# A change to a kernel

A Trainium2 kernel in raw Bass. Each change is traced through the code before it is run; then its result is given, and at the end why.

## The inputs

From the reference program:

~~~python
D_MODEL = 1024
BATCH = 1
SEQ = 512
DEPTH = 2
DEC_BATCH = 8
DEC_SEQ = 4
PAST_LEN = 256
PAGE_SIZE = 128
PLE_DIM = 256
GLA_HEADS = 4
GLA_DK = 64
GLA_DV = 128
GLA_RANK = 16
GLA_GATE_NORM = 16.0
MLSTM_HEADS = 4
MLSTM_DQK = 64
MLSTM_DV = 128
MLSTM_FGATE_BIAS = 3.0
DIFF_HEADS = 4
DIFF_DQK = 64
DIFF_DV = 2 * DIFF_DQK
ROT_DIM = DIFF_DQK // 4
ROPE_THETA = 500000.0
Q_BLOCK = 128
CHUNK = 64
D_FF = -(-8 * D_MODEL // (3 * 256)) * 256
EPS = 1e-6
N_BRANCH = 3
GLA_VW = GLA_HEADS * GLA_DV
MLSTM_VW = MLSTM_HEADS * MLSTM_DV
DIFF_VW = DIFF_HEADS * DIFF_DV
MIX_V = GLA_VW + MLSTM_VW + DIFF_VW
IN_SPLITS = (GLA_HEADS * GLA_DK, GLA_HEADS * GLA_DK, GLA_VW, GLA_VW, GLA_RANK,
             MLSTM_HEADS * MLSTM_DQK, MLSTM_HEADS * MLSTM_DQK, MLSTM_VW, MLSTM_VW, 2 * MLSTM_HEADS,
             2 * DIFF_HEADS * DIFF_DQK, 2 * DIFF_HEADS * DIFF_DQK, DIFF_VW)
D_IN = sum(IN_SPLITS)
kernel_name = 'hybrid_gla_mlstm_diffattn_decode_step'
~~~

The reference program's inputs, by name, type and shape:

~~~text
x_prompt: float32 [1, 512, 1024]
x_sample: float32 [8, 4, 1024]
cache_k: float32 [2, 20, 128, 8, 64]
cache_v: float32 [2, 20, 128, 4, 128]
state_gla: float32 [2, 8, 4, 64, 128]
state_mlstm_c: float32 [2, 8, 4, 64, 128]
state_mlstm_n: float32 [2, 8, 4, 64]
state_mlstm_m: float32 [2, 8, 4]
page_table: int32 [8, 2]
p_prompt: float32 [2, 1, 512, 256]
p_sample: float32 [2, 8, 4, 256]
g_mix: float32 [2, 1024]
w_in: float32 [2, 1024, 4632]
w_gla_gk: float32 [2, 16, 256]
b_gla_gk: float32 [2, 256]
g_gla_norm: float32 [2, 128]
b_mlstm_if: float32 [2, 8]
g_mlstm_norm: float32 [2, 128]
diff_lambda: float32 [2, 4, 64]
g_diff_norm: float32 [2, 128]
w_branch: float32 [2, 1536, 1024]
w_gate: float32 [2, 1024, 3072]
w_out: float32 [2, 1024, 1024]
g_ffn: float32 [2, 1024]
w_ffn_gate: float32 [2, 1024, 2816]
w_ffn_up: float32 [2, 1024, 2816]
w_ffn_down: float32 [2, 2816, 1024]
g_ple: float32 [2, 1024]
w_ple_gate: float32 [2, 1024, 1024]
w_ple_proj: float32 [2, 256, 1024]
g_final: float32 [1024]
~~~

## The kernel

This version passes the check below. Parts that the changes do not touch are left out, as marked.

~~~python
from contextlib import ExitStack
import concourse.bass as bass
from concourse import mybir
F32 = mybir.dt.float32
F32R = mybir.dt.float32r
I32 = mybir.dt.int32
ALU = mybir.AluOpType
ACT = mybir.ActivationFunctionType
AX = mybir.AxisListType
P = 128
D = 1024
KD = D // P
SEQ, DEC_BATCH, DEC_SEQ = 512, 8, 4
NS = DEC_BATCH * DEC_SEQ
T = SEQ + NS
HALF = T // 2
PT = SEQ // P
TILES = [P] * PT + [NS]
DEPTH = 2
PAGE, PAGES = 128, 2
HEADS, DK, DV = 4, 64, 128
# ... lines 22 to 30 left out
COL_GLA, COL_LR, COL_ML, COL_IF, COL_DF = 0, 1536, 1552, 3088, 3096
RAW, SPLIT = 4, 2
KMAX = 8
DOWN_K = [(0, 6), (6, 6), (12, 5), (17, 5)]
class Steps:
    def __init__(self, eng, sem):
        self.eng, self.sem, self.n = eng, sem, 0
    def __call__(self, ins):
        ins.then_inc(self.sem, 1)
        self.n = self.n + 1
        self.eng.wait_ge(self.sem, self.n)
class Between:
    def __init__(self, piece, total):
        self.piece, self.total, self.n = piece, total, 0
# ... lines 45 to 52 left out
        self.layer = 0
# ... lines 54 to 81 left out
def halves(ap):
    return ap.rearrange("p (h n) -> p h n", h=2)
def program(nc, a, c, o):
    ctx = ExitStack()
    with ctx:
# ... lines 87 to 94 left out
            def put(self, name, shape, dt=F32):
                n = 4
                for s in shape[1:]:
                    n *= s
                n = (n + 31) // 32 * 32
                assert self.used + n <= self.size, (name, self.used + n, self.size)
                t = nc.alloc_sbuf_tensor_at(name, shape, dt, offset=self.at + self.used)
                self.used += n
                return t
            def again(self, skip=0):
                return Area(self.at + skip, self.size - skip)
# ... lines 106 to 118 left out
        BLK = T * 4
        fixed = area(10624)
        identR = fixed.put("identR", [P, P], F32R)
        ones = fixed.put("ones", [P, P])
# ... lines 123 to 138 left out
        gains = Alternate([fixed.put(f"gains{i}", [P, 3, KD]) for i in range(2)])
# ... lines 140 to 151 left out
        rB = area(BLK).put("rB", [P, T])
# ... lines 153 to 159 left out
        a_A, a_B, a_MG = (area(8 * BLK) for _ in range(3))
# ... lines 161 to 165 left out
        xH, xL = put2("xH", xs, [P, KD, T], F32R), put2("xL", xs, [P, KD, T], F32R, KD * BLK)
# ... lines 167 to 169 left out
        tail = Area(a_VM.at, a_VM.size + a_T.size)
# ... lines 171 to 180 left out
        A = a_A.again().put("A", [P, 8, T])
# ... lines 182 to 192 left out
        sq0 = a_MG.again().put("sq0", [P, 3, T])
# ... lines 194 to 242 left out
        t = a_MG.again()
# ... lines 244 to 249 left out
        t = tail.again()
# ... lines 251 to 253 left out
        hidH, hidL = put2("hidH", hid_area, [P, KF, T], F32R), put2("hidL", hid_area, [P, KF, T], F32R, KF * BLK)
        t = tail.again(4 * BLK)
        sq2 = t.put("sq2", [P, 3, T])
        e_g = tail.again(6 * BLK).put("e_g", [P, 2, T])
# ... lines 258 to 263 stand in the diff
        G = ctx.enter_context(nc.psum_tensor("G", [P, 2, 2, 512], F32))
        M = ctx.enter_context(nc.psum_tensor("M", [P, 4, 512], F32))
        def out2(slot):
            return G[:, slot, :, 0:HALF]
        M01 = M[:, 0:2, 0:HALF]
        M23 = M[:, 2:4, 0:HALF]
        class Semaphores:
            pass
        s, sems = Semaphores(), []
        def signals(names):
            new = [ctx.enter_context(nc.semaphore(n)) for n in names.split()]
# ... lines 275 to 280 stand in the diff
        s.rreset_in, s.trig_in = signals("rreset_in trig_in")
        s.gst_in, s.mst_in, s.ptok_in = signals("gst_in mst_in ptok_in")
        s.gstore, s.mstore, s.kstore = signals("gstore mstore kstore")
        s.vstore, s.spilled, s.h_back, s.h_back2 = signals("vstore spilled h_back h_back2")
        s.w_in0, s.w_in1, s.w_in2 = signals("w_in0 w_in1 w_in2")
        s.w_in3, s.wh_split, s.wl_split = signals("w_in3 wh_split wl_split")
        s.chunk_done, s.out_taken = signals("chunk_done out_taken")
        s.xh_ready, s.xl_ready, s.sq_ready = signals("xh_ready xl_ready sq_ready")
        s.sq_used, s.stat_ps, s.r_ready = signals("sq_used stat_ps r_ready")
# ... lines 290 to 304 left out
        s.rsign_ps, s.io_in2 = signals("rsign_ps io_in2")
# ... lines 306 to 318 left out
        s.w_in = [s.w_in0, s.w_in1, s.w_in2, s.w_in3]
        s.page = [s.page0, s.page1, s.page2, s.page3]
        s.vpage = [s.vpage0, s.vpage1, s.vpage2, s.vpage3]
        def past(sem):
            return now.layer * per_layer[sem.num]
        per_layer = {x.num: PER_LAYER[x.name] for x in sems if x.name in PER_LAYER}
        CONSTS = 15
# ... lines 326 to 334 stand in the diff
            for dst, src in ((ones, "ones"), (epsc, "epsc"),
                             (gmask, "gmask"), (smask, "smask"), (sbig, "sbig"), (sneg, "sneg"), (sel, "sel"),
                             (selp, "selp"), (seqm, "seqm"), (sign, "sign")):
# ... lines 338 to 385 stand in the diff
                                   ("merge0", 12, 16), ("merge1", 12, 16), ("merge2", 12, 16), ("out", 8, 8),
                                   ("ffn", 2 * KF, 2 * KF), ("down", 4 * KD, KD), ("ple", 10, 16)):
            CHUNK[name], OUT[name] = cc, oo
            cc, oo = cc + chunks, oo + outs
        CHUNK, OUT = Numbers(CHUNK, cc), Numbers(OUT, oo)
        TOK = {"gv": 0, "kd": 5, "mv": 10, "mk": 15, "dv": 20, "dk": 25, "page": 30}
        def load_chunk(sp, n, view, src):
            if n >= RAW:
                sp.wait_ge(s.wl_split, n - (RAW - 1))
            sp.dma_start(view(raw[n % RAW]), src).then_inc(s.w_in[n % RAW], 16)
        def high_chunk(act, n, kb=KD):
            act.wait_ge(s.w_in[n % RAW], w_count(n, 0, 4))
            if n >= SPLIT:
                act.wait_ge(s.chunk_done, n - (SPLIT - 1))
            act.activation(wH[n % SPLIT][:, 0:kb, :], raw[n % RAW][:, 0:kb, :], ACT.Copy).then_inc(s.wh_split, 1)
        def low_chunk(pool, n, kb=KD):
            pool.wait_ge(s.wh_split, n + 1)
            for part in (slice(0, kb // 2), slice(kb // 2, kb)):
                turned = pool.tensor_tensor(wL[n % SPLIT][:, part, :], raw[n % RAW][:, part, :],
                                            wH[n % SPLIT][:, part, :].bitcast(F32), ALU.subtract)
            turned.then_inc(s.wl_split, 1)
        def both_loop(pool, name, count=12, per=4):
            base = CHUNK[name]
            with pool.Fori(0, count // per) as i:
                for j in range(per):
                    n = base + j
                    pool.wait_ge(s.w_in[n % RAW], w_count(n, i, per))
                    pool.wait_ge(s.chunk_done, n + per * i - (SPLIT - 1))
                    for k in (0, KD // 2):
                        half = slice(k, k + KD // 2)
# ... lines 416 to 419 left out
                    for k in (0, KD // 2):
                        half = slice(k, k + KD // 2)
                        turned = pool.tensor_tensor(wL[n % SPLIT][:, half, :], raw[n % RAW][:, half, :],
                                                    wH[n % SPLIT][:, half, :].bitcast(F32), ALU.subtract)
                    turned.then_inc(s.wl_split, 1)
# ... lines 425 to 429 left out
        def load_loop(sp, name, count, kb, source, per=4, first=0):
            base = CHUNK[name]
            def turn(i, start):
                for j in range(per):
                    n = base + j + per * i
                    if start + j >= RAW:
                        sp.wait_ge(s.wl_split, n - (RAW - 1))
                    k = kb(j)
                    sp.dma_start(raw[(base + j) % RAW][:, 0:k, :], source(i, j)).then_inc(s.w_in[(base + j) % RAW], 16)
            with sp.Fori(first, count // per) as i:
                turn(i, RAW)
        def high_loop(act, name, count, per=4):
# ... lines 442 to 444 left out
            with act.Fori(1, count // per) as i:
                for j in range(per):
                    n = base + j
                    act.wait_ge(s.w_in[n % RAW], w_count(n, i, per))
                    act.wait_ge(s.chunk_done, n + per * i - (SPLIT - 1))
                    act.activation(wH[n % SPLIT][:, :, :], raw[n % RAW][:, :, :], ACT.Copy).then_inc(s.wh_split, 1)
        def low_loop(pool, name, count, kb, per=4, first=0):
            base = CHUNK[name]
            with pool.Fori(first, count // per) as i:
                for j in range(per):
                    n = base + j
                    pool.wait_ge(s.wh_split, n + 1 + per * i)
                    pool.tensor_tensor(wL[n % SPLIT][:, 0:kb(j), :], raw[n % RAW][:, 0:kb(j), :],
                                       wH[n % SPLIT][:, 0:kb(j), :].bitcast(F32), ALU.subtract).then_inc(s.wl_split, 1)
        def blocks_product(pe, n, slot, hi, lo, blocks, start, stop):
            for at, (wk, xk) in enumerate(blocks):
                for w, x in ((wH, hi), (wH, lo), (wL, hi)):
                    for half in range(2):
                        mm = pe.matmul(G[:, slot, half, 0:HALF], w[n % SPLIT][:, wk, :],
                                       x[:, xk, half * HALF:(half + 1) * HALF],
                                       start=(start and at == 0 and w is wH and x is hi),
                                       stop=(stop and at == len(blocks) - 1 and w is wL))
            return mm
        def panel_chunk(pe, n, out, hi, lo, i=0, per=0, before=None):
            pe.wait_ge(s.wl_split, n + 1 + per * i)
            if out >= 2 or per:
                pe.wait_ge(s.out_taken, out - 1 + per * i)
            blocks = [(k, k) for k in range(KD)]
            if before is None:
                mm = blocks_product(pe, n, out % 2, hi, lo, blocks, True, True)
            else:
                for k in range(KD):
                    before(k)
                    mm = blocks_product(pe, n, out % 2, hi, lo, blocks[k:k + 1], k == 0, k == KD - 1)
            mm.then_inc(s.chunk_done, 1)
        def panel_piece(pe, name, at):
            j, part = at // 4, at % 4
            n, out = CHUNK[name] + j, OUT[name] + j
            if part == 0:
                pe.wait_ge(s.wl_split, n + 1)
                pe.wait_ge(s.out_taken, out - 1)
            mm = blocks_product(pe, n, out % 2, xH, xL, [(2 * part, 2 * part), (2 * part + 1, 2 * part + 1)],
                                part == 0, part == 3)
            if part == 3:
                mm.then_inc(s.chunk_done, 1)
        def panel_loop(pe, name, count, hi, lo, first=0, per=4):
            base, out = CHUNK[name], OUT[name]
            for j in range(first, per if first else 0):
                panel_chunk(pe, base + j, out + j, hi, lo)
            with pe.Fori(1 if first else 0, count // per) as i:
                for j in range(per):
                    panel_chunk(pe, base + j, out + j, hi, lo, i, per)
        def x_high(act, n, k, sq, gain, h_ready=None):
            if h_ready is not None:
                act.wait_ge(h_ready, past(h_ready) + k + 1)
            act.activation(xH[:, k, :], h[:, k, :], ACT.Copy, scale=gain[:, k:k + 1]).then_inc(s.xh_ready, 1)
            if k >= 3:
                act.wait_ge(s.sq_used, past(s.sq_used) + (KD - 1) * n + k - 2)
            act.activation(sq[:, k % 2 if k else 2, :], h[:, k, :], ACT.Square).then_inc(s.sq_ready, 1)
        def add_square(eng, n, k, sq):
            eng.wait_ge(s.sq_ready, past(s.sq_ready) + KD * n + k + 1)
            if k > 1:
                eng.wait_ge(s.sq_used, past(s.sq_used) + (KD - 1) * n + k - 1)
            eng.tensor_tensor(sq[:, 2, :], sq[:, 2, :], sq[:, k % 2, :], ALU.add).then_inc(s.sq_used, 1)
        def x_low(dve, n, k, gain):
            dve.wait_ge(s.xh_ready, past(s.xh_ready) + KD * n + k + 1)
            dve.scalar_tensor_tensor(out=xL[:, k, :], in0=h[:, k, :], scalar=gain[:, k:k + 1],
                                     in1=xH[:, k, :].bitcast(F32), op0=ALU.mult,
                                     op1=ALU.subtract).then_inc(s.xl_ready, 1)
        def norm_factor(act, step, n):
# ... lines 515 to 524 stand in the diff
        def to_tokens_pe(pe, first, blocks, fill=None):
            for i, n in enumerate(TILES):
                if fill is not None and i >= 2:
                    fill(1)
                if first + i >= 2:
                    pe.wait_ge(s.tok_copied, past(s.tok_copied) + first + i - 1)
                for m, src in enumerate(blocks):
                    mm = pe.transpose(M[0:n, 2 + (first + i) % 2, m * P:(m + 1) * P], src[:, i * P:i * P + n], ident[:, :])
                mm.then_inc(s.tok_ps, 1)
        def to_tokens_act(act, first, dst, cols, shape=None):
            for i, n in enumerate(TILES):
                act.wait_ge(s.tok_ps, past(s.tok_ps) + first + i + 1)
                src = M[0:n, 2 + (first + i) % 2, 0:cols]
                if shape:
                    src = src.rearrange("p (h v) -> p h v", h=shape)
                act.activation(dst(i, n), src, ACT.Copy).then_inc(s.tok_copied, 1)
# ... lines 541 to 551 left out
        def branch_squares(act, b):
            for hd in range(HEADS):
                act.activation(rO[b][:, hd, :], oraw[b][:, hd, :], ACT.Square).then_inc(s.bn_sq, 1)
        def branch_factors(act, b):
# ... lines 556 to 559 left out
            for q, pair in enumerate((slice(0, 2), slice(2, 4))):
                act.wait_ge(s.bn_ln, past(s.bn_ln) + b * HEADS + 2 * (q + 1))
                act.activation(rO[b][:, pair, :], rO[b][:, pair, :], ACT.Exp, scale=-0.5).then_inc(s.bn_r, 1)
        PAIRS = (slice(0, 2), slice(2, 4))
        def branch_high(act, b, q):
            act.wait_ge(s.bn_o, past(s.bn_o) + 2 * b + q + 1)
            act.activation(oH[b][:, PAIRS[q], :], oraw[b][:, PAIRS[q], :], ACT.Copy).then_inc(s.bn_h, 1)
# ... lines 567 to 577 left out
        def branch2_high(act, q, cols):
            act.wait_ge(s.bn_o, past(s.bn_o) + 4 + q + 1)
            act.activation(oH[2][:, ALL[q], cols], oraw[2][:, ALL[q], cols], ACT.Copy).then_inc(s.bn_h, 1)
        def branch2_scaled(dve, q, cols):
            dve.wait_ge(s.bn_r, past(s.bn_r) + 4 + q + 1)
            dve.scalar_tensor_tensor(out=oraw[2][:, ALL[q], cols], in0=oraw[2][:, ALL[q], cols], scalar=ghead[:, 2:3],
                                     in1=rO[2][:, ALL[q], cols], op0=ALU.mult, op1=ALU.mult).then_inc(s.bn_o, 1)
# ... lines 585 to 591 left out
        def branch_low(dve, step, b, q):
            dve.wait_ge(s.bn_o, past(s.bn_o) + 2 * b + q + 1)
            dve.wait_ge(s.bn_h, past(s.bn_h) + 2 * b + q + 1)
            step(dve.tensor_tensor(oL[b][:, PAIRS[q], :], oraw[b][:, PAIRS[q], :], oH[b][:, PAIRS[q], :].bitcast(F32),
                                   ALU.subtract))
            if q:
                dve.sem_inc(s.bn_l, 1)
        def take(dve, out, dst):
            dve.wait_ge(s.chunk_done, out - OUT["gla"] + CHUNK["gla"] + 1)
            dve.tensor_tensor(halves(dst), out2(out % 2), halves(rB[:, :]), ALU.mult).then_inc(s.out_taken, 1)
# ... lines 602 to 611 left out
        lo64 = [slice(0, DK), slice(DK, P)]
        def engines_of(layer):
            def at(x):
                return x[layer:layer + 1]
            last = layer == DEPTH - 1
            def layer_sp(sp):
# ... lines 618 to 630 stand in the diff
                for j in range(2):
                    sp.dma_start(bif[32 + 32 * j:32 + 32 * j + HEADS, :],
                                 at(a["b_mlstm_if"])[:, HEADS * j:HEADS * (j + 1)].rearrange("o p -> p o")).then_inc(s.par_in, 16)
                sp.dma_start(wgk[:, :], at(a["w_gla_gk"]).rearrange("o r e -> (o r) e")).then_inc(s.par_in, 16)
                sp.dma_start(lamv[:, :, :], at(a["diff_lambda"]).partition_broadcast(P).rearrange("p o r d -> p (o r) d")
                             ).then_inc(s.par_in, 16)
                sp.dma_start(lamc[:, :], at(c["lamc"]).rearrange("o p n -> (o p) n")).then_inc(s.par_in, 16)
                sp.dma_start(m_in[:, :], at(a["state_mlstm_m"]).rearrange("o b h -> h (o b)")).then_inc(s.par_in, 16)
                load_loop(sp, "gla", 12, lambda j: KD, lambda i, j: win[:, :, bass.ds(COL_GLA + 4 * P * i + P * j, P)], first=1)
                n = CHUNK["small"]
                sp.wait_ge(s.wl_split, n - (RAW - 1))
# ... lines 642 to 648 stand in the diff
                sp.dma_start(g_reset[:, :], c["greset"]).then_inc(s.greset_in, 16)
                sp.dma_start(r_reset[:, :], c["rreset"]).then_inc(s.rreset_in, 16)
                for q in range(2):
                    sp.dma_start(g_Sin[lo64[q], :, :, :], at(a["state_gla"])[:, :, q:HEADS:2].rearrange(
                        "o b p d v -> d (o b) p v")).then_inc(s.gst_in, 16)
                load_loop(sp, "ml", 12, lambda j: KD, lambda i, j: win[:, :, bass.ds(COL_ML + 4 * P * i + P * j, P)])
                load_df = Between(lambda j: load_chunk(sp, CHUNK["df"] + j, lambda r: r[:, :, :],
                                                       win[:, :, COL_DF + P * j:COL_DF + P * (j + 1)]), 12)
# ... lines 657 to 804 left out
            def gla_act(act, step):
# ... lines 806 to 812 left out
                for m in range(2):
                    act.wait_ge(s.g_b_ready, past(s.g_b_ready) + m + 1)
                    act.activation(g_E[:, m, :], g_b[:, m, :], ACT.Exp, scale=1.0 / 16).then_inc(s.g_e, 1)
                act.wait_ge(s.g_v_ready, past(s.g_v_ready) + 1)
                act.wait_ge(s.g_e, past(s.g_e) + 2)
                act.activation(g_b[:, :, :], g_b[:, :, :], ACT.Exp, scale=-1.0 / 16).then_inc(s.g_e, 1)
                act.activation(g_v[:, :, :], g_v[:, :, :], ACT.Exp, scale=1.0 / 16).then_inc(s.g_e, 1)
# ... lines 820 to 824 left out
                act.activation(A[:, 4:8, :], A[:, 4:8, :], ACT.Silu).then_inc(s.bn_gate, 1)
                for i in range(PT):
                    act.wait_ge(s.g_o_ps, past(s.g_o_ps) + i + 1)
                    act.activation(oraw[0][:, :, i * P:(i + 1) * P], M[:, 1, :].rearrange("p (h t) -> p h t", h=HEADS),
                                   ACT.Copy).then_inc(s.g_o, 1)
                act.wait_ge(s.g_o_ps, past(s.g_o_ps) + PT + 1)
                act.activation(oraw[0][:, :, SEQ:T], M[:, 1, 0:HEADS * NS].rearrange("p (h t) -> p h t", h=HEADS),
                               ACT.Copy).then_inc(s.g_o, 1)
# ... lines 833 to 836 left out
                step(act.activation(r_es[:, :], r_m[:, SEQ:T], ACT.Exp, scale=-1.0))
                act.activation(r_en, r_m[:, :], ACT.Exp, scale=-1.0).then_inc(s.ml_ex, 1)
                to_tokens_act(act, TOK["mv"], lambda i, n: mv[0:n, i, :, 0:DV], HEADS * DV, HEADS)
                to_tokens_act(act, TOK["mk"], lambda i, n: m_kT[0:n, i, :, :], HEADS * DK, HEADS)
                branch_squares(act, 0)
            def gla_dve(dve, step):
                def ml_out(n):
                    if n == 0:
# ... lines 845 to 851 stand in the diff
                for at_row, rows in ((0, RANK), (32, HEADS), (64, HEADS)):
                    ins = dve.tensor_tensor(halves(small[at_row:at_row + rows, :]), ps[at_row:at_row + rows],
                                            halves(rB[at_row:at_row + rows, :]), ALU.mult)
                    if at_row < 64:
                        step(ins)
                ins.then_inc(s.out_taken, 1)
                lambda_late(dve, step)
                for m, bank in enumerate((M01, M23)):
                    dve.wait_ge(s.gz_abs, past(s.gz_abs) + m + 1)
                    step(dve.tensor_scalar(halves(g_E[:, m, :]), bank, bgk[:, m:m + 1], 0.0, ALU.add, ALU.min))
# ... lines 862 to 865 left out
                step(dve.tensor_tensor(g_E[:, :, :], g_E[:, :, :], g_v[:, :, :], ALU.subtract))
                dve.wait_ge(s.greset_in, past(s.greset_in) + 16)
                for m in range(2):
                    dve.tensor_tensor_scan(g_b[:, m, :], g_reset[:, :], g_E[:, m, :], 0.0, ALU.mult,
                                           ALU.add).then_inc(s.g_b_ready, 1)
# ... lines 871 to 888 left out
                dve.tensor_tensor(A[:, 2:4, :], A[:, 2:4, :], g_v[:, :, :], ALU.mult).then_inc(s.g_kd, 1)
# ... lines 890 to 928 left out
                def masked(i):
# ... lines 930 to 932 left out
                    dve.tensor_tensor(g_A[:, i % 2, :, :],
                                      M[:, 0, :].rearrange("p (h t) -> p h t", h=HEADS),
                                      gmask[:, :].unsqueeze(1).to_broadcast([P, HEADS, P]), ALU.mult).then_inc(s.g_at, 1)
                masked(0)
                for n in range(NCH):
# ... lines 938 to 950 left out
                    dve.scalar_tensor_tensor(out=g_S[:, n, 1, :], in0=g_S[:, n - 1, 1, :], scalar=g_dec[:, 1, n:n + 1],
                                             in1=ps[:, 1, :], op0=ALU.mult, op1=ALU.add).then_inc(s.g_s, 1)
# ... lines 953 to 966 left out
                dve.tensor_tensor(g_As[:, :, :], M[0:NS, 0, 0:HEADS * NS].rearrange("p (h t) -> p h t", h=HEADS),
                                  smask[:, :].unsqueeze(1).to_broadcast([NS, HEADS, NS]), ALU.mult).then_inc(s.g_at, 1)
# ... lines 969 to 971 left out
                for b in range(DEC_BATCH):
# ... lines 973 to 977 left out
                    dve.scalar_tensor_tensor(out=g_Sin[:, b, 1, :], in0=g_Sin[:, b, 1, :], scalar=g_dec[:, 1, n:n + 1],
                                             in1=ps[:, 1, :], op0=ALU.mult, op1=ALU.add).then_inc(s.g_s, 1)
# ... lines 980 to 985 left out
            def gla_pe(pe, fill, fill_next):
                pe.wait_ge(s.out_taken, OUT["gla"] + 12)
                to_tokens_pe(pe, TOK["gv"], [gvf[:, m, :] for m in range(4)])
                pe.wait_ge(s.out_taken, OUT["small"] + 1)
# ... lines 990 to 1070 left out
                pe.wait_ge(s.out_taken, OUT["ml"] + 12)
# ... lines 1072 to 1074 left out
            def mlstm_act(act, step):
                act.wait_ge(s.out_taken, OUT["ml"] + 2)
                for q in range(2):
                    act.activation(m_qz[lo64[q], q:HEADS:2, :], B[lo64[q], 0:2, :], ACT.Copy).then_inc(s.ml_qz, 1)
# ... lines 1079 to 1081 left out
                for i, n in enumerate(TILES):
# ... lines 1083 to 1089 left out
                    if i:
                        act.wait_ge(s.ml_t_ps, past(s.ml_t_ps) + i)
                        act.activation(oraw[1][:, :, (i - 1) * P:i * P], M[:, 2, :].rearrange("p (h t) -> p h t", h=HEADS),
                                       ACT.Copy).then_inc(s.ml_o, 1)
# ... lines 1094 to 1096 left out
            def mlstm_dve(dve, step):
                def df_out(n):
# ... lines 1099 to 1104 left out
                    dve.wait_ge(s.chunk_done, CHUNK["df"] + n + 1)
# ... lines 1106 to 1108 left out
                    dve.sem_inc(s.out_taken, 1)
# ... lines 1110 to 1126 left out
                for bank, j0, j1 in ((0, 0, 2), (1, 2, 3)):
                    cols = M[:, bank, 0:20 * (j1 - j0)].rearrange("p (j i k) -> p j i k", j=j1 - j0, i=5)
# ... lines 1129 to 1133 left out
                for p in range(2):
# ... lines 1135 to 1141 left out
                    dve.tensor_copy(m_dec[:, p, 4:12], ps[:, 1, SEQ + DEC_SEQ - 1 - HALF:HALF:DEC_SEQ]).then_inc(s.ml_wi, 1)
# ... lines 1143 to 1333 left out
            def attention_act(act, step, gates):
# ... lines 1335 to 1412 left out
                act.activation(rO[2][:, :, SEQ:T], M[:, 0, 0:HEADS * NS].rearrange("p (h t) -> p h t", h=HEADS), ACT.Ln,
                               scale=1.0 / DV, bias=epsc[:, 0:1]).then_inc(s.bn_ln, 1)
# ... lines 1415 to 1498 left out
            def attention_pe(pe, fill):
# ... lines 1500 to 1574 left out
                for g in range(2):
# ... lines 1576 to 1625 left out
                    pe.transpose(M[:, 1, 3 * P:4 * P], d_o[:, :], ident[:, :]).then_inc(s.sp_tok, 1)
# ... lines 1627 to 1631 left out
            def gate_sigmoid(act, b, m):
                act.wait_ge(s.u_lin, past(s.u_lin) + KD * b + m + 1)
                act.activation(u_g[:, m % 2, :], u_g[:, m % 2, :], ACT.Tanh, scale=0.5).then_inc(s.u_sig, 1)
            def merge_output(dve, step, b, at):
# ... lines 1636 to 1638 left out
                if kind < 2:
                    if at == 0 and b == 0:
                        dve.wait_ge(s.tok_copied, past(s.tok_copied) + TOK["dv"] + 5)
                    dve.wait_ge(s.chunk_done, n + kind + 1)
                    if done >= 2:
                        dve.wait_ge(s.u_mul, past(s.u_mul) + done - 1)
                    dve.tensor_tensor(halves(u), out2(out % 2), halves(rB[:, :]), ALU.mult).then_inc(s.u_lin, 1)
                    dve.wait_ge(s.u_lin, past(s.u_lin) + done + 1)
                    dve.sem_inc(s.out_taken, 1)
# ... lines 1648 to 1651 left out
                else:
                    dve.wait_ge(s.chunk_done, n + 3)
                if b == 0:
                    step(dve.scalar_tensor_tensor(out=halves(MG[:, m, :]), in0=halves(u), scalar=1.0, in1=out2(out % 2),
                                                  op0=ALU.add, op1=ALU.mult))
                    dve.sem_inc(s.out_taken, 1)
                    dve.sem_inc(s.u_mul, 1)
                else:
                    step(dve.scalar_tensor_tensor(out=halves(u), in0=halves(u), scalar=1.0, in1=out2(out % 2),
                                                  op0=ALU.add, op1=ALU.mult))
                    dve.sem_inc(s.out_taken, 1)
                    dve.tensor_tensor(MG[:, m, :], MG[:, m, :], u, ALU.add).then_inc(s.mg_ready, 1)
                    dve.wait_ge(s.mg_ready, past(s.mg_ready) + KD * (b - 1) + m + 1)
                    dve.sem_inc(s.u_mul, 1)
            def merge_piece(pe, b, at):
# ... lines 1667 to 1669 left out
                if part == 0:
                    pe.wait_ge(s.wl_split, n + 1)
# ... lines 1672 to 1682 left out
                if begin:
                    pe.wait_ge(s.out_taken, out - 1)
                mm = blocks_product(pe, n, out % 2, hi, lo, blocks, begin, end)
                if end:
                    mm.then_inc(s.first_done if kind == 2 and o == 0 else s.chunk_done, 1)
            def merged_high(act, m):
                if m == 0:
                    act.wait_ge(s.chunk_done, CHUNK["merge2"])
                act.wait_ge(s.mg_ready, past(s.mg_ready) + KD + m + 1)
                act.activation(mH[:, m, :], MG[:, m, :], ACT.Copy, scale=0.5).then_inc(s.mh_ready, 1)
            def merged_low(dve, m):
                if m == 0:
                    dve.wait_ge(s.chunk_done, CHUNK["merge2"])
                dve.wait_ge(s.mh_ready, past(s.mh_ready) + m + 1)
                dve.scalar_tensor_tensor(out=mL[:, m, :], in0=MG[:, m, :], scalar=0.5, in1=mH[:, m, :].bitcast(F32),
                                         op0=ALU.mult, op1=ALU.subtract).then_inc(s.ml_split, 1)
            def add_to_h(dve, n, name, sem, gain, sq, per=1, last=lambda: None):
                if n == 1:
                    dve.wait_ge(s.h_back, past(s.h_back) + 16)
                for m in range(KD):
                    if n == 1 and m == KD // 2:
                        dve.wait_ge(s.h_back2, past(s.h_back2) + 16)
                    dve.wait_ge(s.chunk_done, CHUNK[name] + per * (m + 1))
                    dve.tensor_tensor(halves(h[:, m, :]), out2((OUT[name] + m) % 2), halves(h[:, m, :]), ALU.add).then_inc(sem, 1)
                    dve.wait_ge(sem, past(sem) + m + 1)
                    dve.sem_inc(s.out_taken, 1)
# ... lines 1709 to 1726 left out
            def embed_act(act):
                act.wait_ge(s.p_copied, past(s.p_copied) + 1)
                act.wait_ge(s.kstore, past(s.kstore) + 16 * 5)
                act.activation(pH[:, :, :], p_raw[:, :, :], ACT.Copy).then_inc(s.ph_ready, 1)
            def embed_dve(dve, step):
# ... lines 1732 to 1737 left out
                dve.tensor_tensor(pL[:, :, :], p_raw[:, :, :], pH[:, :, :].bitcast(F32), ALU.subtract).then_inc(s.pl_ready, 1)
            def ffn_act(act):
                base = CHUNK["ffn"]
                def high(j, i):
                    n = base + j
                    act.wait_ge(s.w_in[n % RAW], w_count(n, i, 4))
                    act.wait_ge(s.chunk_done, n + 4 * i - (SPLIT - 1))
                    act.activation(wH[n % SPLIT][:, :, :], raw[n % RAW][:, :, :], ACT.Copy).then_inc(s.wh_split, 1)
# ... lines 1746 to 1748 left out
                def hidden(u, at):
                    act.wait_ge(s.f_hid, past(s.f_hid) + at + 1)
                    blk = hidH[:, at:at + 1, :] if isinstance(at, int) else hidH[:, bass.ds(at, 1), :]
                    act.activation(blk.rearrange("p o n -> p (o n)"), f_u[:, u, :], ACT.Copy).then_inc(s.fh_ready, 1)
# ... lines 1753 to 1768 left out
            def ffn_dve(dve):
                base, out = CHUNK["ffn"], OUT["ffn"]
                def unit(u, at):
                    dve.wait_ge(s.chunk_done, base + 2 * at + 1)
                    dve.tensor_tensor(halves(f_g[:, u, :]), out2(out % 2), halves(rB[:, :]), ALU.mult).then_inc(s.f_lin, 1)
                    dve.wait_ge(s.f_lin, past(s.f_lin) + at + 1)
                    dve.sem_inc(s.out_taken, 1)
                    dve.wait_ge(s.chunk_done, base + 2 * at + 2)
                    dve.tensor_tensor(halves(f_u[:, u, :]), out2((out + 1) % 2), halves(rB[:, :]), ALU.mult
                                      ).then_inc(s.out_taken, 1)
                    dve.wait_ge(s.out_taken, out + 2 * at + 2)
                    dve.wait_ge(s.f_silu, past(s.f_silu) + at + 1)
                    dve.tensor_tensor(f_u[:, u, :], f_u[:, u, :], f_g[:, u, :], ALU.mult).then_inc(s.f_hid, 1)
                def low(u, at):
# ... lines 1783 to 1785 left out
                    dve.tensor_tensor(lo.rearrange("p o n -> p (o n)"), f_u[:, u, :],
                                      hi.rearrange("p o n -> p (o n)").bitcast(F32), ALU.subtract).then_inc(s.fl_ready, 1)
# ... lines 1788 to 1797 left out
            def ple_act(act):
                base = CHUNK["ple"]
                for at in range(2, 2 + KD + 2):
# ... lines 1801 to 1805 left out
                    if m >= 0:
# ... lines 1807 to 1813 left out
                        else:
                            if m == 0:
                                act.wait_ge(s.gain_in, past(s.gain_in) + 2 * 16 * 3)
                            now.next(lambda: x_high(act, 0, m, sq0, gains[:, 0, :]))
            def proj_output(dve, m):
                dve.wait_ge(s.proj_done, past(s.proj_done) + m + 1)
                dve.tensor_copy(halves(e_p[:, m, :]), out2((OUT["ple"] + m) % 2)).then_inc(s.proj_taken, 1)
                dve.wait_ge(s.proj_taken, past(s.proj_taken) + m + 1)
                dve.sem_inc(s.out_taken, 1)
            def ple_dve(dve, step):
                out = OUT["ple"]
                for m in range(KD):
                    dve.wait_ge(s.chunk_done, CHUNK["ple"] + 2 + m + 1)
                    if m >= 2:
                        dve.wait_ge(s.e_mul, past(s.e_mul) + m - 1)
                    dve.tensor_tensor(halves(e_g[:, m % 2, :]), out2((out + m) % 2), halves(rB[:, :]), ALU.mult).then_inc(s.e_lin, 1)
                    dve.wait_ge(s.e_lin, past(s.e_lin) + m + 1)
                    dve.sem_inc(s.out_taken, 1)
# ... lines 1832 to 1836 left out
                    dve.tensor_tensor(h[:, m, :], h[:, m, :], e_p[:, m, :], ALU.add).then_inc(s.h_ple, 1)
                if not last:
                    now.next(lambda: x_low(dve, 0, KD - 1, gains[:, 0, :]))
            def proj_pe(pe):
                for q in range(2):
                    n = CHUNK["ple"] + q
                    pe.wait_ge(s.wl_split, n + 1)
                    for o_at in range(4):
                        out = OUT["ple"] + 4 * q + o_at
                        pe.wait_ge(s.out_taken, out - 1)
# ... lines 1847 to 1849 left out
                    pe.sem_inc(s.chunk_done, 1)
            def down_pe(pe):
                def output(m, i, per):
                    for j, (k0, kb) in enumerate(DOWN_K):
                        n = CHUNK["down"] + 4 * m + j
                        pe.wait_ge(s.wl_split, n + 1 + 4 * per * i)
                        if per == 0 and m == 0:
                            pe.wait_ge(s.fl_ready, past(s.fl_ready) + k0 + kb)
                        if j == 0:
                            pe.wait_ge(s.out_taken, OUT["down"] + m - 1 + per * i)
                        mm = blocks_product(pe, n, (OUT["down"] + m) % 2, hidH, hidL, [(k, k0 + k) for k in range(kb)],
                                            j == 0, j == 3)
                        mm.then_inc(s.chunk_done, 1)
# ... lines 1863 to 1879 left out
            def layer_act(act, step):
# ... lines 1881 to 1899 left out
                act.wait_ge(s.wl_split, CHUNK["out"])
# ... lines 1901 to 1906 left out
                for m in range(KD):
                    if m < KD - SPLIT:
                        high_chunk(act, CHUNK["out"] + SPLIT + m)
                    else:
                        high_chunk(act, CHUNK["ffn"] + m - (KD - SPLIT))
                    x_high(act, 1, m, sq1, gains[:, 1, :], s.h_mix)
                high_chunk(act, CHUNK["ffn"] + 2)
                norm_factor(act, step, 1)
                ffn_act(act)
                for n in range(SPLIT, 4 * KD + SPLIT):
                    if n < 4 * KD:
                        high_chunk(act, CHUNK["down"] + n, DOWN_K[n % 4][1])
                    else:
                        high_chunk(act, CHUNK["ple"] + n - 4 * KD)
                    if n % 4 == 1 and n > SPLIT:
                        x_high(act, 2, n // 4 - 1, sq2, gains[:, 2, :], s.h_ffn)
                for n in range(2, 4):
                    high_chunk(act, CHUNK["ple"] + n)
                norm_factor(act, step, 2)
                ple_act(act)
            def layer_pe(pe):
                def stats_between(k):
                    if k == 2:
# ... lines 1930 to 1940 stand in the diff
                gla_pe(pe, Between(lambda n: panel_piece(pe, "ml", n), 48), fill_df)
                mlstm_pe(pe, fill_df)
                fill = Between(lambda n: merge_piece(pe, n // 48, n % 48), 3 * 48)
                attention_pe(pe, fill)
                embed_pe(pe)
                fill.rest()
                panel_chunk(pe, CHUNK["out"], OUT["out"], mH, mL, before=lambda k: pe.wait_ge(s.ml_split, past(s.ml_split) + k + 1))
                for m in range(1, KD):
                    panel_chunk(pe, CHUNK["out"] + m, OUT["out"] + m, mH, mL)
                panel_chunk(pe, CHUNK["ffn"], OUT["ffn"], xH, xL, before=x_there(pe, 1))
                stats(pe, 1, sq1)
                panel_chunk(pe, CHUNK["ffn"] + 1, OUT["ffn"] + 1, xH, xL)
                panel_loop(pe, "ffn", 2 * KF, xH, xL, 2)
# ... lines 1954 to 1956 left out
                stats(pe, 2, sq2)
                for m in range(KD):
                    panel_chunk(pe, CHUNK["ple"] + 2 + m, OUT["ple"] + KD + m, xH, xL, before=x_there(pe, 2) if m == 0 else None)
# ... lines 1960 to 1991 left out
        def final_act(act):
            for i, n in ((0, P), (PT, NS)):
                cols = slice(0, PT) if n == P else slice(PT, PT + 1)
                act.wait_ge(s.stat_ps, past(s.stat_ps) + 1)
                act.activation(y_r[0:n, cols], G[0:n, 1, 0, cols], ACT.Ln, scale=1.0 / D, bias=epsc[0:n, 0:1]).then_inc(s.y_ln, 1)
            for i, n in ((0, P), (PT, NS)):
                cols = slice(0, PT) if n == P else slice(PT, PT + 1)
                act.wait_ge(s.y_ln, 2)
                act.activation(y_r[0:n, cols], y_r[0:n, cols], ACT.Exp, scale=-0.5).then_inc(s.r_ready, 1)
            act.wait_ge(s.r_ready, past(s.r_ready) + 2)
            for at, i in enumerate(Y_ORDER):
                n = TILES[i]
                act.wait_ge(s.y_ps, at + 1)
                act.activation(io_tok[0:n, i, 0:512], y_bank(i, 0)[0:n, :], ACT.Copy, scale=y_r[0:n, i:i + 1]).then_inc(s.y_act, 1)
# ... lines 2006 to 2012 left out
        def final_square(act, k):
            if k >= 3:
                act.wait_ge(s.sq_used, past(s.sq_used) + k - 2)
            act.activation(sq0[:, k % 2 if k else 2, :], h[:, k, :], ACT.Square).then_inc(s.sq_ready, 1)
            act.activation(y_f[:, k, :], h[:, k, :], ACT.Copy, scale=gfin[:, k:k + 1]).then_inc(s.y_ready, 1)
# ... lines 2018 to 2024 left out
        def final_pe(pe):
            pe.wait_ge(s.out_taken, OUT["gla"])
# ... lines 2027 to 2030 left out
            pe.wait_ge(s.sq_used, past(s.sq_used) + KD - 1)
# ... lines 2032 to 2040 left out
        def final_sp(sp):
            for at, i in enumerate(Y_ORDER):
# ... lines 2043 to 2046 left out
                sp.dma_start(dst, io_tok[0:n, i, :]).then_inc(s.io_out, 16)
# ... lines 2048 to 2101 left out
def constants():
# ... lines 2103 to 2120 left out
    half = DK // 8
# ... lines 2122 to 2162 left out
~~~

## The check

Each version is built for the chip and then run in the instruction-level simulator with its race detector on. The run must end, and the outputs must be finite and agree with the reference within bounds. A version can fail by a data race, a semaphore race, a deadlock, NaN or inf, wrong values, a read of memory that it has not written, or a refusal by the build. The simulator fills memory that was never written with NaN and refuses most reads of bytes that still belong to an earlier tile.

## Change 1, to the kernel above

~~~diff
--- before.py
+++ after.py
@@ -258,6 +258,8 @@
         e_p = a_A.again().put("e_p", [P, KD, T])
         ident = identR[:, :].bitcast(F32)
         consts_in = tail.again().put("consts_in", [P, 4, P])
+        gain_rows = tail.again(4 * P * 4).put("gain_rows", [3 * KD, P])
+        sq_start = a_MG.again().put("sq_start", [P, KD, T])
         io_tok = Area(a_A.at, 2 * 8 * BLK).put("io_tok", [P, 5, D])
         y_f = x_first.again().put("y_f", [P, KD, T])
         spill = o["spill"]
@@ -275,6 +277,7 @@
             sems.extend(new)
             return new
         s.const_in, s.io_in, s.io_turned, s.io_copied, s.io_out = signals("const_in io_in io_turned io_copied io_out")
+        s.io_in3, s.io_in4, s.gain_turned, s.gain_ready = signals("io_in3 io_in4 gain_turned gain_ready")
         s.mask_in, s.mask_ready = signals("mask_in mask_ready")
         s.y_ready, s.y_ps, s.y_ln, s.y_act, s.y_dve = signals("y_ready y_ps y_ln y_act y_dve")
         s.gain_in, s.par_in, s.greset_in = signals("gain_in par_in greset_in")
@@ -326,9 +329,21 @@
         def start_sp(sp):
             sp.dma_start(consts_in[:, 0, :], c["ident"]).then_inc(s.mask_in, 16)
             prompt = a["x_prompt"].rearrange("a (i p) d -> p (a i) d", p=P)
-            sp.dma_start(io_tok[:, 0:PT, 0:D // 2], prompt[:, :, 0:D // 2]).then_inc(s.io_in, 16)
+            win = a["w_in"][0:1].rearrange("o (k p) e -> p (o k) e", p=P)
+            def quarter(q, landed):
+                cols = slice(q * D // 4, (q + 1) * D // 4)
+                sp.dma_start(io_tok[:, 0:PT, cols], prompt[:, :, cols]).then_inc(landed, 16)
+            def chunk(j):
+                load_chunk(sp, CHUNK["gla"] + j, lambda r: r[:, :, :], win[:, :, COL_GLA + P * j:COL_GLA + P * (j + 1)])
+            quarter(0, s.io_in)
             sp.dma_start(io_tok[0:NS, PT, :], a["x_sample"].rearrange("b t d -> (b t) d")).then_inc(s.io_in, 16)
-            sp.dma_start(io_tok[:, 0:PT, D // 2:D], prompt[:, :, D // 2:D]).then_inc(s.io_in2, 16)
+            chunk(0)
+            quarter(1, s.io_in2)
+            quarter(2, s.io_in3)
+            chunk(1)
+            quarter(3, s.io_in4)
+            chunk(2)
+            chunk(3)
         def consts_sp(sp):
             for j, src in enumerate(("big", "neg", "rot")):
                 sp.dma_start(consts_in[:, 1 + j, :], c[src]).then_inc(s.const_in, 16)
@@ -338,48 +353,91 @@
                 sp.dma_start(dst[:], c[src]).then_inc(s.const_in, 16)
             sp.dma_start(gfin[:, :], a["g_final"].rearrange("(k p) -> p k", p=P)).then_inc(s.const_in, 16)
             sp.dma_start(pages[:, :], a["page_table"].rearrange("(o b) n -> o (b n)", o=1)).then_inc(s.const_in, 16)
+        def turned_block(k):
+            return M[:, 2 * (k % 2):2 * (k % 2) + 2, :].rearrange("p b n -> p (b n)")[:, 0:T]
+        def start_turn(pe, k):
+            if k % 2 == 0 and k:
+                pe.wait_ge((s.io_in2, s.io_in3, s.io_in4)[k // 2 - 1], 16)
+            if k >= 2:
+                pe.wait_ge(s.io_copied, k - 1)
+                pe.wait_ge(s.xl_ready, k - 1)
+            for i, n in enumerate(TILES):
+                bank, col = (2 * (k % 2) + i // PT, (i % PT) * P)
+                pe.transpose(M[:, bank, col:col + n], io_tok[0:n, i, k * P:(k + 1) * P],
+                             ident[0:n, 0:n]).then_inc(s.io_turned, 1)
+        def start_block(pe, n, k):
+            if k == 0:
+                pe.wait_ge(s.wl_split, n + 1)
+            pe.wait_ge(s.xl_ready, k + 1)
+            mm = blocks_product(pe, n, n % 2, xH, xL, [(k, k)], k == 0, k == KD - 1)
+            if k == KD - 1:
+                mm.then_inc(s.chunk_done, 1)
         def start_pe(pe):
+            pe.wait_ge(s.mask_ready, 1)
+            pe.wait_ge(s.gain_in, 16 * 3)
+            pe.transpose(G[:, 1, 1, 0:3 * KD], gain_rows[:, :], ident[0:3 * KD, 0:3 * KD]).then_inc(s.gain_turned, 1)
             pe.wait_ge(s.io_in, 2 * 16)
-            pe.wait_ge(s.mask_ready, 1)
-            for k in range(KD):
-                if k == KD // 2:
-                    pe.wait_ge(s.io_in2, 16)
-                if k >= 2:
-                    pe.wait_ge(s.io_copied, 2 * (k - 1))
-                for i, n in enumerate(TILES):
-                    bank, col = (2 * (k % 2) + i // PT, (i % PT) * P)
-                    pe.transpose(M[:, bank, col:col + n], io_tok[0:n, i, k * P:(k + 1) * P],
-                                 ident[0:n, 0:n]).then_inc(s.io_turned, 1)
+            for k in range(4):
+                start_turn(pe, k)
+            for k in range(4):
+                start_block(pe, 0, k)
+                start_turn(pe, 4 + k)
+            for n, k in ((0, 4), (0, 5), (1, 0), (0, 6), (1, 1), (0, 7)):
+                start_block(pe, n, k)
+            for k in range(2, KD):
+                start_block(pe, 1, k)
         def start_dve(dve):
-            dve.wait_ge(s.mask_in, 16)
-            dve.tensor_copy(identR[:, :], consts_in[:, 0, :]).then_inc(s.mask_ready, 1)
+            dve.wait_ge(s.gain_turned, 1)
+            dve.tensor_copy(gains[:, :, :], G[:, 1, 1, 0:3 * KD].rearrange("p (j k) -> p j k", j=3)).then_inc(s.gain_ready, 1)
             for k in range(KD):
                 dve.wait_ge(s.io_turned, 5 * (k + 1))
-                dve.tensor_copy(h[:, k, 0:SEQ], M[:, 2 * (k % 2), :]).then_inc(s.io_copied, 1)
-                dve.tensor_copy(h[:, k, SEQ:T], M[:, 2 * (k % 2) + 1, 0:NS]).then_inc(s.io_copied, 1)
+                dve.wait_ge(s.xh_ready, k + 1)
                 if k == 0:
-                    dve.wait_ge(s.gain_in, 16 * 3)
-                else:
-                    x_low(dve, 0, k - 1, gains[:, 0, :])
-            x_low(dve, 0, KD - 1, gains[:, 0, :])
+                    dve.wait_ge(s.gain_ready, 1)
+                dve.scalar_tensor_tensor(out=xL[:, k, :], in0=turned_block(k), scalar=gains[:, 0, k:k + 1],
+                                         in1=xH[:, k, :].bitcast(F32), op0=ALU.mult,
+                                         op1=ALU.subtract).then_inc(s.xl_ready, 1)
+                dve.tensor_copy(h[:, k, :], turned_block(k)).then_inc(s.io_copied, 1)
+            for k in (6, 7):
+                start_square_sum(dve, k)
             dve.wait_ge(s.const_in, 16 * CONSTS)
             dve.tensor_copy(ident8[:, :].rearrange("p (j x) -> p j x", j=4),
                             consts_in[:, 0, :].rearrange("p (j x) -> p j x", j=4)[:, :, 0:2 * DEC_SEQ])
             dve.tensor_copy(bigR[:, :], consts_in[:, 1, :])
             dve.tensor_copy(negR[:, :], consts_in[:, 2, :]).then_inc(s.mask_ready, 1)
+            for n in range(2):
+                dve.wait_ge(s.chunk_done, n + 1)
+                dve.tensor_copy(halves(A[:, n, :]), out2(n)).then_inc(s.out_taken, 1)
+        def start_square_sum(eng, k):
+            eng.wait_ge(s.sq_ready, k + 1)
+            if k > 1:
+                eng.wait_ge(s.sq_used, k - 1)
+            eng.tensor_tensor(sq_start[:, 0, :], sq_start[:, 0, :], sq_start[:, k, :], ALU.add).then_inc(s.sq_used, 1)
         def start_act(act):
-            act.wait_ge(s.gain_in, 16 * 3)
+            for j, n in enumerate(("g_mix", "g_ffn", "g_ple")):
+                act.dma_start(gain_rows[KD * j:KD * (j + 1), :],
+                              a[n][0:1].rearrange("o (k p) -> (o k) p", p=P)).then_inc(s.gain_in, 16)
+            act.wait_ge(s.mask_in, 16)
+            act.activation(identR[:, :], consts_in[:, 0, :], ACT.Copy).then_inc(s.mask_ready, 1)
+            def square(k):
+                act.wait_ge(s.io_copied, k + 1)
+                act.activation(sq_start[:, k, :], h[:, k, :], ACT.Square).then_inc(s.sq_ready, 1)
+            act.wait_ge(s.gain_ready, 1)
             for k in range(KD):
-                act.wait_ge(s.io_copied, 2 * (k + 1))
-                x_high(act, 0, k, sq0, gains[:, 0, :])
-                if k in (1, 2):
-                    high_chunk(act, CHUNK["gla"] + k - 1)
+                act.wait_ge(s.io_turned, 5 * (k + 1))
+                act.activation(xH[:, k, :], turned_block(k), ACT.Copy, scale=gains[:, 0, k:k + 1]).then_inc(s.xh_ready, 1)
+                if k in (1, 4):
+                    high_chunk(act, CHUNK["gla"] + k // 4)
+                if k:
+                    square(k - 1)
+            square(KD - 1)
             act.wait_ge(s.const_in, 16 * CONSTS)
         def start_pool(pool):
-            for n in range(SPLIT):
-                low_chunk(pool, n)
-            for k in range(1, KD):
-                add_square(pool, 0, k, sq0)
+            low_chunk(pool, 0)
+            start_square_sum(pool, 1)
+            low_chunk(pool, 1)
+            for k in range(2, 6):
+                start_square_sum(pool, k)
             pool.wait_ge(s.const_in, 16 * CONSTS)
         CHUNK, OUT, cc, oo = {}, {}, 0, 0
         for name, chunks, outs in (("gla", 12, 12), ("small", 1, 1), ("ml", 12, 12), ("df", 12, 12),
@@ -515,10 +573,10 @@
             act.wait_ge(s.stat_ps, past(s.stat_ps) + n + 1)
             step(act.activation(halves(rB[:, :]), M01, ACT.Ln, scale=1.0 / D, bias=epsc[:, 0:1]))
             act.activation(rB[:, :], rB[:, :], ACT.Exp, scale=-0.5).then_inc(s.r_ready, 1)
-        def stats(pe, n, sq):
+        def stats(pe, n, sq, total=2):
             pe.wait_ge(s.sq_used, past(s.sq_used) + (KD - 1) * (n + 1))
             for half in range(2):
-                mm = pe.matmul(M[:, half, 0:HALF], ones[:, :], sq[:, 2, half * HALF:(half + 1) * HALF], start=True, stop=True)
+                mm = pe.matmul(M[:, half, 0:HALF], ones[:, :], sq[:, total, half * HALF:(half + 1) * HALF], start=True, stop=True)
             mm.then_inc(s.stat_ps, 1)
         def x_there(pe, n):
             return lambda k: pe.wait_ge(s.xl_ready, past(s.xl_ready) + KD * n + k + 1)
@@ -618,13 +676,12 @@
                 def load_gains(layer):
                     for j, n in enumerate(("g_mix", "g_ffn", "g_ple")):
                         sp.dma_start(gains[:, j, :], a[n][layer:layer + 1].rearrange("o (k p) -> p (o k)", p=P)).then_inc(s.gain_in, 16)
-                if layer == 0:
-                    load_gains(0)
                 win = at(a["w_in"]).rearrange("o (k p) e -> p (o k) e", p=P)
-                for j in range(4):
-                    load_chunk(sp, CHUNK["gla"] + j, lambda r: r[:, :, :], win[:, :, COL_GLA + P * j:COL_GLA + P * (j + 1)])
                 if layer == 0:
                     consts_sp(sp)
+                else:
+                    for j in range(4):
+                        load_chunk(sp, CHUNK["gla"] + j, lambda r: r[:, :, :], win[:, :, COL_GLA + P * j:COL_GLA + P * (j + 1)])
                 for j, n in enumerate(("g_gla_norm", "g_mlstm_norm", "g_diff_norm")):
                     sp.dma_start(ghead[:, j:j + 1], at(a[n]).rearrange("o p -> p o")).then_inc(s.par_in, 16)
                 sp.dma_start(bgk[:, :], at(a["b_gla_gk"]).rearrange("o (k p) -> p (o k)", p=P)).then_inc(s.par_in, 16)
@@ -642,7 +699,7 @@
                 for at_col, col in ((0, COL_LR), (32, COL_IF), (64, COL_IF + HEADS), (96, COL_IF)):
                     sp.dma_start(raw[n % RAW][:, :, at_col:at_col + 32], win[:, :, col:col + 32]).then_inc(s.w_in[n % RAW], 16)
                 if layer == 0:
-                    sp.wait_ge(s.io_copied, 2 * KD)
+                    sp.wait_ge(s.io_copied, KD)
                 else:
                     sp.wait_ge(s.h_ple, KD * layer)
                 sp.dma_start(spill, h[:, :, :]).then_inc(s.spilled, 16)
@@ -845,7 +902,9 @@
                         dve.wait_ge(s.spilled, past(s.spilled) + 16)
                     take(dve, OUT["ml"] + n, B[:, n, :] if n < 4 else mvf[:, n - 4, :] if n < 8 else B[:, n - 4, :])
                 taken = Between(ml_out, 12)
-                for n in range(12):
+                for n in range(0 if layer else 2, 12):
+                    if layer == 0 and n == 2:
+                        step(dve.tensor_tensor(A[:, 0:2, :], A[:, 0:2, :], rB[:, :].unsqueeze(1).to_broadcast([P, 2, T]), ALU.mult))
                     take(dve, OUT["gla"] + n, A[:, n, :] if n < 4 else gvf[:, n - 4, :] if n < 8 else A[:, n - 4, :])
                 dve.wait_ge(s.chunk_done, CHUNK["small"] + 1)
                 ps = out2(OUT["small"] % 2)
@@ -1930,11 +1989,16 @@
                         if layer == 0:
                             pe.wait_ge(s.const_in, 16 * CONSTS)
                             pe.matmul(M[:, 3, 0:2], consts_in[:, 3, :], ones[:, 0:2], start=True, stop=True).then_inc(s.rsign_ps, 1)
-                        stats(pe, 0, sq0)
+                            stats(pe, 0, sq_start, 0)
+                        else:
+                            stats(pe, 0, sq0)
                 n, out = CHUNK["gla"], OUT["gla"]
-                panel_chunk(pe, n, out, xH, xL, before=x_there(pe, 0))
-                panel_chunk(pe, n + 1, out + 1, xH, xL, before=stats_between)
-                panel_loop(pe, "gla", 12, xH, xL, 2)
+                if layer == 0:
+                    panel_chunk(pe, n + 2, out + 2, xH, xL, before=stats_between)
+                else:
+                    panel_chunk(pe, n, out, xH, xL, before=x_there(pe, 0))
+                    panel_chunk(pe, n + 1, out + 1, xH, xL, before=stats_between)
+                panel_loop(pe, "gla", 12, xH, xL, 2 if layer else 3)
                 pe.wait_ge(s.par_in, past(s.par_in) + 16 * 10)
                 panel_chunk(pe, CHUNK["small"], OUT["small"], xH, xL)
                 fill_df = Between(lambda n: panel_piece(pe, "df", n), 48)
~~~

### Trace

1. Hunks in order.
- Allocations: `gain_rows` [24,128] at `tail`+2048; `sq_start` [P,8,T] over all of `a_MG`.
- Four new semaphores: `io_in3`, `io_in4`, `gain_turned`, `gain_ready`.
- `start_sp`: four column quarters of the prompt, with gla chunks 0 and 1 between them and chunks 2 and 3 after them.
- `start_pe`: gain transpose into `G[:,1,1,0:24]`; block transposes into M; panels 0 and 1 into G slots 0 and 1.
- `start_dve`: gains, xL and h from PSUM, square sums 6 and 7, raw copies of panels 0 and 1 into `A[:,0:2]`.
- `start_act`: gain DMAs, identR, xH from PSUM, squares. `start_pool`: low chunks 0 and 1, sums 1 to 5.
- `stats` takes a block index. `layer_sp` drops the layer-0 gain and chunk loads; the spill waits for `io_copied` at KD.
- `gla_dve`: starts at n=2 in layer 0 and multiplies `A[:,0:2]` by `rB`. `layer_pe`: starts at chunk 2 in layer 0, with the statistics inside it.

2. Space and old bytes. `consts_in` is 4*128*4 = 2048 bytes, so `gain_rows` begins just behind it. BLK is 544*4 = 2176; `sq_start` is 17408, exactly `a_MG`. Could an early DMA land in blocks 3 to 7 of `a_MG`, which `sq0` did not cover? The DMAs for `g_reset` and `g_Sin` follow `sp.wait_ge(s.wl_split, n - (RAW - 1))` with n=12, so 9. Chunk 8 reaches that only after `chunk_done` 7, and PE issued the statistics in chunk 2, so the sums are finished. The placement of the `par_in` targets is left out.

3. Gains. Three ACT DMAs give `gain_in` 48; PE waits for 48 and for `mask_ready` 1. Input is 24 partitions by 128, identity 24 by 24, output [128,24]; row 8j+k becomes `gains[:, j, k]`. DVE copies with `gain_ready`; ACT waits for it before the first scale, and DVE waits for it itself at k=0. PE reuses G slot 1 only after `xl_ready` 1, which follows that copy.

4. M banks. Block k uses banks 0,1 or 2,3. ACT reads k first; DVE waits `xh_ready` k+1, so the two never read one bank together. `start_turn` for k=2 waits `io_copied` 1 and `xl_ready` 1, which ends all readers of block 0; k=7 waits for 6 and 6, ending block 5. `turned_block` reads 512+32 contiguous columns. The xL instruction has one PSUM tensor and one SBUF tensor, which VectorE allows.
The later `rsign` matmul writes bank 3 while DVE may still copy h block 7? Panel 2 first waits `out_taken` 1, incremented by a DVE copy behind the h copies. The statistics on banks 0 and 1 need `sq_used` 7, hence `sq_ready` 8, hence `io_copied` 8.

5. Input quarters. 256 columns are two blocks. k=2 waits `io_in2`, k=4 `io_in3`, k=6 `io_in4`; k=0 waits two DMAs, 32. The mapping is right.

6. Start-up cycle? `start_block(0,0)` needs `wl_split` 1, from Pool after ACT's `high_chunk` at k=1, which needs `io_turned` 10, issued in the first PE loop. ACT at k=4 needs 25, issued directly after that block. Panel 1 begins after (0,5), when ACT has all it needs for chunk 1. Pool performs sums 1 to 5 and DVE 6 and 7: DVE's k=6 waits `sq_ready` 7 and `sq_used` 5; k=7 waits 8 and 6. The total of 7 matches `KD - 1`. No cycle here.

7. Layer 0 ACT. The statistics now sit in chunk 2, which needs ACT's high part of chunk 2. If `norm_factor(act, step, 0)` preceded that, nothing would move. Those `layer_act` lines are left out. The printed ffn place puts `high_chunk(act, CHUNK["ffn"] + 2)` before `norm_factor(act, step, 1)`, so no printed line shows a hang.

8. Panels. Each group keeps its own G slot, start at k=0 and stop at k=7, so interleaving panels 0 and 1 shares no bank. Panel 2 waits `out_taken` 1, panel 3 waits 2; the Fori then starts at 4. `panel_loop` with first=3 issues only j=3 before it. DVE's two start copies plus ten takes make 12.

9. `A` over `io_tok`. `A[:,0:2]` covers bytes 0 to 4352, where `io_tok` lies. The copies wait `chunk_done` 1 and 2, which follow the last transpose on PE. The Trainium skill states that matmuls complete in program order, and DVE also saw `io_turned` 40. No overlap in time.

10. The multiply. Writer: `dve.tensor_copy(halves(A[:, n, :]), out2(n)).then_inc(s.out_taken, 1)`, n=0 then 1. Reader, same engine: `step(dve.tensor_tensor(A[:, 0:2, :], A[:, 0:2, :], rB...))`. What makes the n=1 copy complete before that read? `step` waits after its own instruction, not before. The printed `gla_dve` path has no DVE wait for `out_taken` 2.
Through `rB`: `r_ready` comes from `stat_ps`, which PE raises inside panel 2. Panel 2 waited only `out - 1` = 1. So the chain covers `A[:,0]` and stops short of `A[:,1]`. Only panel 3 waits for 2, and the multiply comes before `take(n=2)`, which needs just `chunk_done` 3.

11. Does DVE order suffice? The Trainium skill says the DRAIN between VectorE instructions does not make a same-engine read-after-write safe, and asks for a semaphore. This kernel does the same elsewhere: `dve.wait_ge(s.out_taken, out + 2 * at + 2)` stands between writing and rereading `f_u`, and `gain_ready` is waited for by its own writer. The `layer_dve` lines between start and `gla_dve` are left out; a stepped instruction there would cover the copy, but none is printed.

12. Counters and remaining places. The spill's `io_copied` 8 matches eight copies. `mask_ready` goes from ACT to DVE along `gain_turned`, so its increments are ordered. DVE lost its own `mask_in` wait, but `gain_turned` follows ACT's wait for it. Later readers of A wait for counts behind the multiply on DVE.

13. Weighing. Arithmetic, banks, start-up order and counts hold. One access without a printed ordering is the multiply's read of `A[:,1,:]` after the copy that increments `out_taken` to 2. The likely failure is a data race there. The unprinted DVE lines could close it, so confidence is moderate; a hang through unprinted ACT order ranks behind.

Verdict before the run: it fails with a data race (chance of passing: 42 in 100).

### Result

The version passed the check. It also gave the right result on a Trainium2 chip.

## Why change 1 passed

A near version failed with a data race:

~~~text
PsumBankConflict: PSUM bank conflict (core 0): Activation READ(M) and the earlier DVE READ(M) both use PSUM bank 4, partitions 0-31, and nothing orders them: the earlier instruction is DVE instruction #2 and engine Activation is only synchronized with DVE instructions through #1.
Prior Instruction I-18149 : DVE TensorCopy wait:S[io_turned]>=5 out=[dt.float32@h_82_set:[[4352, 128], [1, 544]]] in=[dt.float32@M_set:[[2048, 128], [1, 544]]]  update:S[io_copied]++1
[cut]
~~~

From that version to this one:

~~~diff
--- before.py
+++ after.py
@@ -392,11 +392,11 @@
             for k in range(KD):
                 dve.wait_ge(s.io_turned, 5 * (k + 1))
-                dve.tensor_copy(h[:, k, :], turned_block(k)).then_inc(s.io_copied, 1)
+                dve.wait_ge(s.xh_ready, k + 1)
                 if k == 0:
                     dve.wait_ge(s.gain_ready, 1)
-                dve.wait_ge(s.xh_ready, k + 1)
                 dve.scalar_tensor_tensor(out=xL[:, k, :], in0=turned_block(k), scalar=gains[:, 0, k:k + 1],
                                          in1=xH[:, k, :].bitcast(F32), op0=ALU.mult,
                                          op1=ALU.subtract).then_inc(s.xl_ready, 1)
+                dve.tensor_copy(h[:, k, :], turned_block(k)).then_inc(s.io_copied, 1)
             for k in (6, 7):
                 start_square_sum(dve, k)
~~~

The easiest place to break was the first read of each turned block. ACT and DVE both read the same banks of M: ACT with `act.activation(xH[:, k, :], turned_block(k), ...)`, DVE with the xL instruction and the copy to `h`.

In this version `dve.wait_ge(s.xh_ready, k + 1)` stands before both DVE reads, so ACT has finished with the block. The other direction is closed through PE: `start_turn` for block k+2 waits `io_copied` and `xl_ready` at k+1, and ACT reads that block only at `io_turned` 5*(k+3).

The near version put `dve.tensor_copy(h[:, k, :], turned_block(k))` ahead of the wait. Its message names I-18149, a copy waiting only `io_turned` >= 5: block 0. ACT was synchronized with DVE through #1, likely the gains copy it met through `gain_ready`; the conflicting ACT read is likely the first xH activation. G takes four banks, so PSUM bank 4 is M's bank 0.

The rule stands in both the message and the Trainium skill: two engines may not access one bank and quadrant unordered, reads against reads included. By that page the near version could also collide on a chip, if the two reads overlap; no chip run of it is shown.

The trace in hindsight. Step 4 visited the real risk and closed it with the right line. The forecast went wrong in step 13, on the ground laid in steps 10 and 11. Step 10 asked "What makes the n=1 copy complete before that read?", and step 13 took the lack of a printed wait as a likely race.

That gave too little weight to the left-out `layer_dve` lines, though steps 11 and 13 granted that they could close the gap. The printed code shows that waits are left out there: the multiply and every `take` read `rB`, yet no printed DVE line on that path waits for `r_ready`. So more ordering precedes `gla_dve` than is printed, and silence there proved nothing.

Step 11 also dropped half of its source: the Trainium skill says that one intervening DVE op, like a semaphore, removed the measured stale read.

The passing run reported no race at the multiply; which instruction orders `A[:, 1, :]` is not shown. Recounted, the numbers in steps 2 to 9 and 12 hold.

To carry over. When ACT and DVE are both made to read one PSUM block directly, check that the wait for the first engine's read stands before the second engine's first access, not merely before the instruction that needs the first one's result.
